# Two mixer layers with feed-forward, cross-attention, expert-choice routing and final norm

A Trainium2 kernel in raw Bass, and a series of changes to it. Each change is traced through the code, then its result is given.

The kernel runs 256 tokens of width 1024 through two mixing layers, a feed-forward, a cross-attention, 16 routed experts and a final norm. The sync queue streams weights through six SBUF slots, each refilled only after the tensor queue has counted it on `slot_used`. The tensor engine writes its products into the eight PSUM banks of `psA` and `psB`, and the scalar and vector engines evacuate them, each turned half of a normed tile being copied by one of the two. In the expert loop the seeded sums stay in `psA` across all 16 trips while `psB` serves the gate, up, turn and down steps. Named semaphores order every hand-over between queues, including which of the two readers may use a PSUM bank.

## The inputs

The reference program's inputs, by name, type and shape:

~~~text
x: float32 [1, 256, 1024]
mix_pre_g: float32 [1, 1024]
w_in: float32 [1, 1024, 7176]
b_forget: float32 [1, 8]
sgu_norm_g: float32 [1, 1024]
w_spatial: float32 [1, 8, 128, 128]
b_spatial: float32 [1, 8, 128]
w_out: float32 [1, 1024, 1024]
mix_post_g: float32 [1, 1024]
ffn_pre_g: float32 [1, 1024]
w_gate: float32 [1, 1024, 2816]
w_up: float32 [1, 1024, 2816]
w_down: float32 [1, 2816, 1024]
ffn_post_g: float32 [1, 1024]
mem_2: float32 [1, 256, 1024]
norm_mix_g_2: float32 [1, 1024]
w_in_2: float32 [1, 1024, 2064]
pool_w_2: float32 [1, 4, 64, 64]
pool_scale_2: float32 [1, 256]
mlstm_conv_w_2: float32 [1, 5, 512]
mlstm_gate_b_2: float32 [1, 16]
mlstm_norm_g_2: float32 [1, 256]
q_norm_g_2: float32 [1, 64]
k_norm_g_2: float32 [1, 64]
w_out_2: float32 [1, 1024, 1024]
norm_mem_g_2: float32 [1, 1024]
ca_wq_2: float32 [1, 1024, 512]
ca_wkv_2: float32 [1, 1024, 1024]
ca_wo_2: float32 [1, 512, 1024]
norm_ffn_g_2: float32 [1, 1024]
router_w_2: float32 [1, 1024, 16]
expert_w_gu_2: float32 [1, 16, 1024, 4096]
expert_w_down_2: float32 [1, 16, 2048, 1024]
final_norm_g_2: float32 [1024]
~~~

## The kernel

This version passes the check below. Parts that the changes do not touch are left out, as marked.

~~~python
from contextlib import ExitStack
import numpy as np
import concourse.bass as bass
from concourse import mybir
F32 = mybir.dt.float32
I32 = mybir.dt.int32
ALU = mybir.AluOpType
ACT = mybir.ActivationFunctionType
AX = mybir.AxisListType
P = 128
TOK, D = 256, 1024
TT = TOK // P
KT = D // P
NC = 512
EPS = 1e-6
NEG = -1e30
H1 = 8
DFF = 2816
FFT = DFF // P
GU = 256
N_GU = DFF // GU
ML_H, ML_D = 4, 64
AT_H, AT_KV, AT_D = 8, 2, 64
CA_H = 4
POOL_WINDOWS = (2, 4, 8, 16)
CONV = 5
NE, CAP, EFF = 16, 32, 2048
SLOTS = 6
SLOT = 4096
GU_SLOTS = D // P
DN_SLOTS = EFF // NC
E_SLOTS = GU_SLOTS + DN_SLOTS
W1 = dict(u=0, vs=1024, q=2048, k=3072, va=4096, ga=5120, gb=6144, f=7168)
W2 = dict(up=0, mq=256, mv=768, gates=1280, aq=1296, ak=1808)
VECS = [("mix_pre_g", 8), ("ffn_pre_g", 8), ("norm_mix_g_2", 8), ("norm_mem_g_2", 8),
        ("b_spatial", 8), ("mlstm_conv_w_2", CONV * 4), ("pool_scale_2", 2)]
ROW = {}
for _n, _k in VECS:
    ROW[_n] = sum(k for _, k in VECS[:len(ROW)])
NROW = sum(k for _, k in VECS)
CONSTS = [("ident", P), ("anti", P), ("le", P), ("ones", P), ("le_rev", P), ("ones2", P),
          ("neg_gt", P), ("neg_lt", P), ("sel", H1 * P), ("iota", CAP), ("cos", TT * 32), ("sin", TT * 32)]
CCOL = {}
for _n, _k in CONSTS:
    CCOL[_n] = sum(k for _, k in CONSTS[:len(CCOL)])
NCONST = sum(k for _, k in CONSTS)
def constants():
    m, n = np.arange(P)[:, None], np.arange(P)[None, :]
    c = np.zeros((P, NCONST), np.float32)
    def put(name, a):
        c[:a.shape[0], CCOL[name]:CCOL[name] + a.shape[1]] = a
# ... lines 52 to 60 left out
    put("iota", np.tile(np.arange(CAP), (P, 1)))
# ... lines 62 to 74 left out
def build(nc, A, out):
    ctx = ExitStack()
    with ctx:
        def sb(name, width, dt=F32, parts=P):
            return ctx.enter_context(nc.sbuf_tensor(name, [parts, width], dt))
        sems = {}
        def sig(name):
            if name not in sems:
                sems[name] = ctx.enter_context(nc.semaphore(name))
            return sems[name]
# ... lines 85 to 102 left out
        X = x_res[:, :].rearrange("p (t n) -> p t n", t=TT)
        XN = xn_b[:, :].rearrange("p (t n) -> p t n", t=TT)
        HT = hT_b[:, :].rearrange("p (k n) -> p k n", k=KT)
        YA = ya_b[:, :].rearrange("p (t n) -> p t n", t=TT)
        VS = vs_b[:, :].rearrange("p (t n) -> p t n", t=TT)
        SG = sb_b[:, :].rearrange("p (t n) -> p t n", t=TT)
        def C(name, w=P, parts=P, off=0):
            return cst[0:parts, CCOL[name] + off:CCOL[name] + off + w]
# ... lines 111 to 114 left out
        psA = ctx.enter_context(nc.psum_tensor("psA", [P, 4, NC], F32))
        psB = ctx.enter_context(nc.psum_tensor("psB", [P, 4, NC], F32))
        plan = []
        where = {}
        def k_major(w):
            return w.rearrange("(k p) n -> p k n", p=P)
        def add(name, pieces):
            where[name] = len(plan)
            s = slot[len(plan) % SLOTS]
            plan.append([(f(s), src) for f, src in pieces])
        def add_cols(name, w, c0, n=NC):
            src = k_major(w)
            h = KT // 2
            add(name, [(lambda s, a=a: s[:, 0:KT * n].rearrange("p (k n) -> p k n", k=KT)[:, a:a + h, :],
                        src[:, a:a + h, c0:c0 + n]) for a in (0, h)])
        def add_rows(name, w, k0, nk):
            src = k_major(w)
            h = nk // 2
            add(name, [(lambda s, a=a: s.rearrange("p (k n) -> p k n", k=4)[:, a:a + h, :],
                        src[:, k0 + a:k0 + a + h, :]) for a in (0, h)])
# ... lines 135 to 157 left out
        N_DENSE = len(plan)
        DOWN_LAST = f"down{(FFT - 1) // 4}"
        def after_slot(eng, name):
            eng.wait_ge(sig("slot_used"), where[name] + 1)
        TURNS = ("n1", "mg", "n2", "mem", "n3", "n4", "n5")
        NORMS = ("n1", "n2", "n3", "n4", "n5")
        def turn_no(tag, k):
            return TURNS.index(tag) * (KT // 2) + k + 1
        def loaded_sem(i):
            return sig(f"slot_loaded{i % SLOTS}")
        block = ctx.enter_context(nc.Block())
        @block.sync
        def _(sp):
            sp.dma_start(X, A["x"][0].rearrange("(t p) n -> p t n", p=P)).then_inc(sig("x_loaded"), 16)
            for name, n in VECS:
                v = A[name][0]
                if name == "b_spatial":
                    src = v
                elif name == "mlstm_conv_w_2":
                    src = v.rearrange("j (c p) -> (j c) p", p=P)
                else:
                    src = v.rearrange("(k p) -> k p", p=P)
                sp.dma_start(xn_b[ROW[name]:ROW[name] + n, 0:P], src).then_inc(sig("vecs_loaded"), 16)
            sp.dma_start(cst[:, :], A["consts"]).then_inc(sig("consts_loaded"), 16)
            sp.dma_start(big[:, 0:H1 * P].rearrange("p (g s) -> p g s", g=H1),
                         A["w_spatial"][0].rearrange("g t s -> t g s")).then_inc(sig("ws_loaded"), 16)
            def load(i):
                if i >= SLOTS:
                    sp.wait_ge(sig("slot_used"), i - SLOTS + 1)
                for dst, src in plan[i]:
                    sp.dma_start(dst, src).then_inc(loaded_sem(i), 16)
            for i in range(N_DENSE):
                load(i)
            with sp.Fori(0, NE) as e:
                for j in range(E_SLOTS):
                    i = N_DENSE + j
                    sp.wait_ge(sig("slot_used"), e * E_SLOTS + (i - SLOTS + 1))
                    s = slot[i % SLOTS]
                    for h in range(2):
                        if j < GU_SLOTS:
                            w = A["expert_w_gu_2"][0].rearrange("e k n -> (e k) n")
                            src = w[bass.ds(e * D + j * P, P), h * 2048:(h + 1) * 2048]
                            dst = s[:, h * 2048:(h + 1) * 2048]
                        else:
                            w = A["expert_w_down_2"][0].rearrange("e (k p) n -> (e k) p n", p=P)
                            src = w[bass.ds(e * (EFF // P) + (j - GU_SLOTS) * 4 + 2 * h, 2), :, :].rearrange("k p n -> p k n")
                            dst = s[:, h * 2048:(h + 1) * 2048].rearrange("p (k n) -> p k n", k=2)
                        sp.dma_start(dst, src).then_inc(loaded_sem(i), 16)
            sp.wait_ge(sig("y_ready"), 1)
            sp.dma_start(out[0].rearrange("(t p) n -> p t n", p=P), XN).then_inc(sig("out_stored"), 16)
            sp.wait_ge(sig("out_stored"), 16)
        QK = ya_b[:, 0:1280].rearrange("p (t h d) -> p t h d", t=TT, d=AT_D)
        AV = ya_b[:, 1280:1536].rearrange("p (t n) -> p t n", t=TT)
        UP = ya_b[:, 1536:2048].rearrange("p (t n) -> p t n", t=TT)
        YT = vs_b[:, :].rearrange("p (k n) -> p k n", k=KT)
        CQ = sb_b[:, 0:1040].rearrange("p (c n) -> p c n", c=4)
        EX = sb_b[:, 1040:1808].rearrange("p (d n) -> p d n", d=2)
        band = aux[:, 0:2048].rearrange("p (g s t) -> p g s t", g=4, s=TT)
        PD = aux[0:64, 2048:3072].rearrange("p (g t) -> p g t", g=4)
        KmT = big[:, 0:1024].rearrange("p (h n) -> p h n", h=CA_H)
        Vm = big[:, 1024:2048].rearrange("p (t n) -> p t n", t=TT)
        QM = big[:, 2048:3072].rearrange("p (c n) -> p c n", c=4)
        VM = big[:, 3072:3592].rearrange("p (t h d) -> p t h d", t=TT, d=65)
        OG = big[:, 3592:4104].rearrange("p (t n) -> p t n", t=TT)
        OM = big[:, 4104:5144].rearrange("p (h g t d) -> p h g t d", h=ML_H, g=2, d=65)
        AM = big[:, 5144:5912].rearrange("p (d n) -> p d n", d=2)
        YM = big[:, 2048:2560].rearrange("p (t n) -> p t n", t=TT)
        YSQ = big[:, 4104:4616]
        RQ = xn_b[:, 0:1280].rearrange("p (t i n) -> p t i n", t=TT, n=P)
        RT = xn_b[:, 1280:1920].rearrange("p (a h n) -> p a h n", a=2, n=32)
# ... lines 228 to 231 left out
        QC = ya_b[:, 0:1024].rearrange("p (h n) -> p h n", h=4)
        OC = ya_b[:, 1024:2048].rearrange("p (h n) -> p h n", h=4)
        P3 = sb_b[:, :].rearrange("p (h t k) -> p h t k", h=4, t=TT)
        PT3 = aux[:, 0:2048].rearrange("p (h k q) -> p h k q", h=4, k=2)
        QT = big[:, 0:2048].rearrange("p (h n) -> p h n", h=H1)
        KTt = big[:, 2048:4096].rearrange("p (h n) -> p h n", h=H1)
        VA = big[:, 4096:6144].rearrange("p (t n) -> p t n", t=TT)
        PB = aux[:, :].rearrange("p (h n) -> p h n", h=H1)
        PTb = xn_b[:, 0:1536].rearrange("p (h n) -> p h n", h=4)
        WS = big[:, 0:1024].rearrange("p (g s) -> p g s", g=H1)
        WT = big[:, 1024:2048].rearrange("p (g t) -> p g t", g=H1)
        HF = big[:, 0:FFT * TOK].rearrange("p (k n) -> p k n", k=FFT)
        MEM = vs_b[:, :].rearrange("p (t n) -> p t n", t=TT)
        MEMT = ya_b[:, :].rearrange("p (k n) -> p k n", k=KT)
        SIL = sb_b[:, 0:1024].rearrange("p (b c n) -> p b c n", b=2, c=2)
        XT = big[:, 0:KT * NE * CAP].rearrange("p (k n) -> p k n", k=KT)
        SEL = sb_b[:, 0:1024].rearrange("p (t n) -> p t n", t=TT)
        GS = sb_b[:, 1024:2048].rearrange("p (t n) -> p t n", t=TT)
        XC = ya_b[:, 0:256].rearrange("p (k n) -> p k n", k=KT)
        GSC = ya_b[:, 256:512].rearrange("p (t r n) -> p t r n", t=TT, r=4)
        GC = ya_b[:, 512:768].rearrange("p (t n) -> p t n", t=TT)
        SL = ya_b[:, 768:1280]
        HE = ya_b[:, 1280:1792]
        HTE = vs_b[:, 0:512].rearrange("p (c n) -> p c n", c=4)
        DN = vs_b[:, 512:1024]
        AFT = vs_b[0:NE, 1024:1280]
        TKW = vs_b[0:NE, 1280:1536]
        POS = vs_b[0:NE, 1536:1792]
        MSK = vs_b[0:NE, 1792:2048]
        SS, VV, RR, T_a, T_b = st[:, 0:4], st[:, 4:24], st[:, 24:44], st[:, 44:64], st[:, 64:84]
        LF = st[:, 84:100].rearrange("p (t h) -> p t h", t=TT)
        NM = st[:, 100:116]
        LS = st[:, 116:132]
        BN = st[:, 132:156].rearrange("p (t c s) -> p t c s", t=TT, c=2)
        MV = st[:, 156:160].rearrange("p (t s) -> p t s", t=TT)
        ZF = st[:, 160:192]
        ZE = st[:, 192:208]
        ZL = st[:, 208:224]
        TK8 = st[:, 224:288]
        EM = st[:, 288:304].rearrange("p (t h) -> p t h", t=TT)
        AFF = st[:, 84:116].rearrange("p (t e) -> p t e", t=TT)
        POST = st[:, 224:256].rearrange("p (t e) -> p t e", t=TT)
        c_rows = sb("c_rows", TOK, parts=H1)
        CN = c_rows[:, :]
        AR, ARR, MPN, MPNR, NMR, NMRR, MP = (gain[0:H1, i * TOK:(i + 1) * TOK] for i in range(7))
        GP = sb("GP", TT * 4 * 8)
# ... lines 278 to 281 left out
        def _(pe):
            used = [0]
            def ready(name):
                i = where[name]
                assert i == used[0], name
                pe.wait_ge(loaded_sem(i), 32 * (i // SLOTS + 1))
                return slot[i % SLOTS]
            def done(ins):
                used[0] += 1
                ins.then_inc(sig("slot_used"), 1)
                return ins
            def cols_of(name, n=NC):
                return ready(name).rearrange("p (k n) -> p k n", k=KT)
            def wait_h(tag, k):
                b = k // 2
                pe.wait_ge(sig("hT_act"), TURNS.index(tag) * 2 + b // 2 + 1)
                if b > 0:
                    pe.wait_ge(sig("hT_dve"), TURNS.index(tag) * 2 + (b - 1) // 2 + 1)
            def transposes(tag, src, made=None):
                for t in range(TT):
                    if made is None:
                        pe.wait_ge(sig("rows_normed"), NORMS.index(tag) * TT + t + 1)
                    else:
                        pe.wait_ge(sig(made[0]), made[1])
                    for k in range(KT):
                        ins = pe.transpose(psB[:, k // 2, (k % 2) * TOK + t * P:(k % 2) * TOK + (t + 1) * P],
                                           src[:, t, k * P:(k + 1) * P], ident)
                        if t == TT - 1 and k % 2 == 1:
                            ins.then_inc(sig("turned"), 1)
            def tok_major(pair, w, src=HT, tag=None):
                for t in range(TT):
                    for k in range(KT):
                        if tag and t == 0:
                            wait_h(tag, k)
                        ins = pe.matmul(psA[:, 2 * pair + t, :], src[:, k, t * P:(t + 1) * P], w[:, k, :],
                                        start=(k == 0), stop=(k == KT - 1))
                return ins
            def feat_major(pair, w, src=HT, tag=None, n=4):
                for f in range(n):
                    for k in range(KT):
                        if tag and f == 0:
                            wait_h(tag, k)
                        ins = pe.matmul(psA[:, 2 * pair + f // 2, (f % 2) * TOK:(f % 2 + 1) * TOK],
                                        w[:, k, f * P:(f + 1) * P], src[:, k, :],
                                        start=(k == 0), stop=(k == KT - 1))
                return ins
            pe.wait_ge(sig("consts_loaded"), 16)
            pe.wait_ge(sig("vecs_loaded"), 16 * len(VECS))
            pe.transpose(psA[:, 0, 0:NROW], xn_b[0:NROW, 0:P], C("ident", NROW, NROW)).then_inc(sig("cols_tr"), 1)
            pe.wait_ge(sig("ws_loaded"), 16)
            for g in range(H1):
                ins = pe.transpose(psA[:, 2 + g // 4, (g % 4) * P:(g % 4 + 1) * P], WS[:, g, :], ident)
            ins.then_inc(sig("ws_tr"), 1)
            transposes("n1", XN)
            pe.wait_ge(sig("cols_ready"), 1)
            done(tok_major(0, cols_of("vs0"), tag="n1"))
            pe.wait_ge(sig("wT_ready"), 1)
            done(tok_major(1, cols_of("vs1")))
            pe.wait_ge(sig("small_loaded"), 16 * 9)
            for t in range(TT):
                for k in range(KT):
                    ins = pe.matmul(psB[:, 0, t * 8:(t + 1) * 8], HT[:, k, t * P:(t + 1) * P],
                                    wf[:, k * 8:(k + 1) * 8], start=(k == 0), stop=(k == KT - 1))
            ins.then_inc(sig("f_mm"), 1)
            for c in range(2):
                pe.wait_ge(sig("vs_gelu"), c + 1)
                done(tok_major(c, cols_of(f"u{c}")))
            pe.wait_ge(sig("logf_ready"), 1)
            pe.matmul(psB[0:8, 0, 0:TOK], LF[:, 0, :], cst[:, CCOL["le"]:CCOL["le"] + TOK], start=True, stop=False)
            pe.matmul(psB[0:8, 0, P:TOK], LF[:, 1, :], C("le"), start=False, stop=True).then_inc(sig("c_mm"), 1)
            pe.wait_ge(sig("vln_ready"), TT)
            pe.wait_ge(sig("c_ready"), 1)
            for t in range(TT):
                for g in range(H1):
                    ins = pe.matmul(psB[:, 2 * t + g // 4, (g % 4) * P:(g % 4 + 1) * P], WT[:, g, :],
                                    VS[:, t, g * P:(g + 1) * P], start=True, stop=True)
                ins.then_inc(sig("mix_mm"), 1)
            for c in range(2):
                pe.wait_ge(sig("u_gelu"), c + 1)
                done(tok_major(c, cols_of(f"ga{c}")))
# ... lines 362 to 367 left out
            def scores1(grp):
                for b in range(4):
                    h = 4 * grp + b
                    if grp == 0:
                        pe.wait_ge(sig("ya_mix"), TT)
                        pe.wait_ge(sig("k_ready"), 1)
                        pe.wait_ge(sig("q_ready"), 1)
                    else:
                        pe.wait_ge(sig("p1_exp"), 4)
                        pe.wait_ge(sig("k_ready"), 2)
                    for t in range(TT):
                        n = (t + 1) * P
                        o = t * P
                        pe.matmul(psB[:, b, o:o + n], QT[:, h, t * P:(t + 1) * P], KTt[:, h, 0:n], start=True, stop=False)
                        pe.matmul(psB[:, b, o:o + n], C("sel", P, H1, h * P), CN[:, 0:n], start=False, stop=False)
                        ins = pe.matmul(psB[:, b, o + t * P:o + n], ident, C("neg_gt"), start=False, stop=True)
                ins.then_inc(sig("s1_mm"), 1)
            def turn1(grp):
                pe.wait_ge(sig("p1_exp"), 8)
                if grp == 1:
                    pe.wait_ge(sig("pt1_ready"), 1)
                    pe.wait_ge(sig("yb_ready"), 1)
                for b in range(4):
                    h = 4 * grp + b
                    for j in range(3):
                        ins = pe.transpose(psB[:, b, j * P:(j + 1) * P], PB[:, h, j * P:(j + 1) * P], ident)
                ins.then_inc(sig("pt1_tr"), 1)
            def values1(grp):
                pe.wait_ge(sig("pt1_ready"), grp + 1)
                for b in range(4):
                    h = 4 * grp + b
                    o = (b % 2) * TOK
                    v = [VA[:, t, h * P:(h + 1) * P] for t in range(TT)]
                    pe.matmul(psB[:, b // 2, o:o + P], PTb[:, b, 0:P], v[0], start=True, stop=True)
                    pe.matmul(psB[:, b // 2, o + P:o + 2 * P], PTb[:, b, P:2 * P], v[0], start=True, stop=False)
                    ins = pe.matmul(psB[:, b // 2, o + P:o + 2 * P], PTb[:, b, 2 * P:3 * P], v[1], start=False, stop=True)
                ins.then_inc(sig("pv1_mm"), 1)
# ... lines 405 to 579 left out
            for h in range(CA_H):
                for t in range(TT):
                    ins = pe.matmul(psB[:, h, t * TOK:(t + 1) * TOK], QC[:, h, t * P:(t + 1) * P], KmT[:, h, :],
                                    start=True, stop=True)
            ins.then_inc(sig("s3_mm"), 1)
            for h in range(CA_H):
                pe.wait_ge(sig("p3_ready"), h + 1)
                for t in range(TT):
                    for k in range(2):
                        ins = pe.transpose(psB[:, h, k * TOK + t * P:k * TOK + (t + 1) * P],
                                           P3[:, h, t, k * P:(k + 1) * P], ident)
                ins.then_inc(sig("pt3_tr"), 1)
            for h in range(CA_H):
# ... lines 593 to 599 left out
            for t in range(TT):
                for c in range(2):
                    for k in range(4):
                        ins = pe.matmul(psA[:, 2 * c + t, :], OC[:, k, t * P:(t + 1) * P], w[:, k, c * NC:(c + 1) * NC],
                                        start=(k == 0), stop=(k == 3))
            done(ins)
            assert used[0] == N_DENSE
            transposes("n5", XN)
            pe.wait_ge(sig("x4_ready"), 1)
            for t in range(TT):
                for c in range(2):
                    ins = pe.matmul(psA[:, 2 * c + t, :], ident, X[:, t, c * NC:(c + 1) * NC], start=True, stop=True,
                                    skip_group_check=True)
            ins.then_inc(sig("sums"), 1)
            wait_h("n5", KT - 1)
            for t in range(TT):
                for k in range(KT):
                    ins = pe.matmul(psB[:, 0, t * NE:(t + 1) * NE], HT[:, k, t * P:(t + 1) * P],
                                    wr2[:, k * NE:(k + 1) * NE], start=(k == 0), stop=(k == KT - 1))
            ins.then_inc(sig("router_mm"), 1)
            pe.wait_ge(sig("aff_ready"), 1)
            for t in range(TT):
                ins = pe.transpose(psB[0:NE, 1, t * P:(t + 1) * P], AFF[:, t, :], ident)
            ins.then_inc(sig("aff_tr"), 1)
            pe.wait_ge(sig("pos_ready"), 1)
            for t in range(TT):
                ins = pe.transpose(psB[:, 2, t * NE:(t + 1) * NE], POS[:, t * P:(t + 1) * P], C("ident", NE, NE))
            ins.then_inc(sig("pos_tr"), 1)
            pe.wait_ge(sig("sel_ready"), 1)
# ... lines 629 to 636 left out
            with pe.Fori(0, NE) as e:
                pe.wait_ge(sig("e_gsc"), e + 1)
                for t in range(TT):
                    ins = pe.matmul(psB[:, 3, t * P:(t + 1) * P], GSC[:, t, :, :].rearrange("p r n -> p (r n)"), ident,
                                    start=True, stop=True)
                ins.then_inc(sig("e_gc_mm"), 1)
                pe.wait_ge(sig("e_xc"), e + 1)
                for k in range(GU_SLOTS):
                    i = N_DENSE + k
                    pe.wait_ge(loaded_sem(i), e * (32 * E_SLOTS // SLOTS) + 32 * (i // SLOTS + 1))
                    for o in range(2):
                        for j in range(4):
                            ins = pe.matmul(psB[32 * j:32 * j + 32, o, :], XC[:, k, :],
                                            slot[i % SLOTS][:, o * EFF + j * NC:o * EFF + (j + 1) * NC],
                                            start=(k == 0), stop=(k == GU_SLOTS - 1), skip_group_check=True)
                    ins.then_inc(sig("slot_used"), 1)
                pe.wait_ge(sig("e_he"), e + 1)
                pe.wait_ge(sig("e_gc"), e + 1)
                for c in range(4):
                    ins = pe.transpose(psB[:, 3, c * P:(c + 1) * P], HE[:, c * P:(c + 1) * P], ident)
                ins.then_inc(sig("e_he_tr"), 1)
                pe.wait_ge(sig("e_hte"), e + 1)
                for j in range(DN_SLOTS):
                    i = N_DENSE + GU_SLOTS + j
                    pe.wait_ge(loaded_sem(i), e * (32 * E_SLOTS // SLOTS) + 32 * (i // SLOTS + 1))
                    for c2 in range(2):
                        for n in range(2):
                            for r in range(2):
                                c = 2 * c2 + r
                                g = 2 * n + r
                                ins = pe.matmul(psB[32 * g:32 * g + 32, 2, :], HTE[:, c, 32 * j:32 * j + 32],
                                                slot[i % SLOTS][:, c * D + n * NC:c * D + (n + 1) * NC],
                                                start=(j == 0 and c2 == 0), stop=(j == DN_SLOTS - 1 and c2 == 1),
                                                skip_group_check=True)
                    ins.then_inc(sig("slot_used"), 1)
                pe.wait_ge(sig("e_dn"), e + 1)
                for n in range(2):
                    for t in range(TT):
                        ins = pe.matmul(psA[:, 2 * n + t, :], GC[64 * n:64 * n + 64, t, :], DN[64 * n:64 * n + 64, :],
                                        start=False, stop=True, skip_group_check=True)
                ins.then_inc(sig("sums"), 1)
        @block.scalar
        def _(act):
            a = nc.scalar
            def hT_copies(tag, row, dst, scaled=True):
                for b in range(0, 4, 2):
                    act.wait_ge(sig("turned"), turn_no(tag, b))
                    for k in (2 * b, 2 * b + 1):
                        src = psB[:, b, (k % 2) * TOK:(k % 2 + 1) * TOK]
                        if scaled:
                            ins = a.activation(dst[:, k, :], src, ACT.Copy, scale=cols[:, row + k:row + k + 1])
                        else:
                            ins = a.copy(dst[:, k, :], src)
                    ins.then_inc(sig("hT_act"), 1)
            def square(tag, src):
                ins = a.activation(XN[:, 0, :], src, ACT.Square, accum_out=SS[:, 0:1])
                ins.then_inc(sig("squares"), 1)
            act.wait_ge(sig("x_loaded"), 16)
            act.wait_ge(sig("cols_tr"), 1)
            square("n1", X[:, 0, :])
            act.wait_ge(sig("cols_ready"), 1)
            hT_copies("n1", ROW["mix_pre_g"], HT)
            for c in range(2):
                after_slot(act, f"vs{c}")
                a.activation(VS[:, :, c * NC:(c + 1) * NC], psA[:, 2 * c:2 * c + 2, :], ACT.Gelu_apprx_tanh).then_inc(sig("vs_gelu"), 1)
            act.wait_ge(sig("z1_ready"), 1)
            a.activation(ZE[:, :], ZE[:, :], ACT.Exp, scale=-1.0).then_inc(sig("z1_exp"), 1)
            act.wait_ge(sig("z1_exp"), 1)
            a.activation(ZL[:, :], ZE[:, :], ACT.Ln, bias=1.0).then_inc(sig("z1_ln"), 1)
            for c in range(2):
                after_slot(act, f"u{c}")
                a.activation(YA[:, :, c * NC:(c + 1) * NC], psA[:, 2 * c:2 * c + 2, :], ACT.Gelu_apprx_tanh).then_inc(sig("u_gelu"), 1)
            for c in range(2):
                after_slot(act, f"ga{c}")
                a.activation(SG[:, :, c * NC:(c + 1) * NC], psA[:, 2 * c:2 * c + 2, :], ACT.Sigmoid).then_inc(sig("ga_sig"), 1)
            for c in range(2):
                after_slot(act, f"k{c}")
# ... lines 714 to 723 left out
            for grp in range(2):
                if grp == 1:
                    after_slot(act, "gb1")
                    act.wait_ge(sig("yag_ready"), 2)
                    a.activation(SG[:, :, NC:2 * NC], psA[:, 2:4, :], ACT.Sigmoid).then_inc(sig("gb_sig"), 1)
                    act.wait_ge(sig("pv1_mm"), 1)
                act.wait_ge(sig("pt1_tr"), grp + 1)
                a.copy(PTb[:, :, :], psB[:, :, 0:3 * P]).then_inc(sig("pt1_ready"), 1)
                if grp == 0:
                    after_slot(act, "gb0")
                    act.wait_ge(sig("yag_ready"), 2)
                    a.activation(SG[:, :, 0:NC], psA[:, 0:2, :], ACT.Sigmoid).then_inc(sig("gb_sig"), 1)
            hT_copies("mg", 0, HT, scaled=False)
            for c in range(2):
                after_slot(act, f"wout{c}")
                for t in range(TT):
                    ins = a.activation(junkA[:, :], psA[:, 2 * c + t, :], ACT.Square, accum_out=SS[:, 2 * c + t:2 * c + t + 1])
                    ins.then_inc(sig("post_squares"), 1)
                    act.wait_ge(sig("post_squares"), 2 * c + t + 1)
            act.wait_ge(sig("x1_ready"), 1)
            square("n2", X[:, 0, :])
# ... lines 745 to 755 left out
            for i in range(4):
                a.activation(junkA[:, :], psA[:, i, :], ACT.Square, accum_out=SS[:, i:i + 1]).then_inc(sig("post_squares"), 1)
                act.wait_ge(sig("post_squares"), 4 + i + 1)
            after_slot(act, "wkv0")
            a.copy(KmT, psB[:, 0:2, :].rearrange("p b (f n) -> p (b f) n", f=2)).then_inc(sig("mk_ready"), 1)
# ... lines 761 to 831 left out
            square("n4", X[:, 0, :])
            hT_copies("n4", ROW["norm_mem_g_2"], HT)
            after_slot(act, "wq")
            a.copy(QC, psA[:, 0:2, :].rearrange("p b (f n) -> p (b f) n", f=2)).then_inc(sig("qc_ready"), 1)
# ... lines 836 to 851 left out
            for t in range(TT):
                ins = a.activation(AFF[:, t, :], psB[:, 0, t * NE:(t + 1) * NE], ACT.Exp, bias=T_a[:, t:t + 1],
                                   accum_out=T_b[:, t:t + 1])
            ins.then_inc(sig("aff_exp"), 1)
            for k in range(1, KT, 2):
                act.wait_ge(sig("xt_mm"), k + 1)
                act.wait_ge(sig("xt_ready"), k)
                a.copy(XT[:, k, :], psB[:, k % 2, :]).then_inc(sig("xt_ready"), 1)
            with act.Fori(0, NE) as e:
                act.wait_ge(sig("slot_used"), e * E_SLOTS + (N_DENSE + GU_SLOTS))
                a.activation(SL, psB[:, 0, :], ACT.Silu).then_inc(sig("e_sl"), 1)
                act.wait_ge(sig("e_he_tr"), e + 1)
                a.copy(HTE, psB[:, 3, :].rearrange("p (c n) -> p c n", c=4)).then_inc(sig("e_hte"), 1)
            act.wait_ge(sig("sums"), NE + 1)
            for i in range(4):
                a.activation(junkA[:, :], psA[:, i, :], ACT.Square, accum_out=SS[:, i:i + 1]).then_inc(sig("post_squares"), 1)
                act.wait_ge(sig("post_squares"), 8 + i + 1)
        @block.gpsimd
        def _(pool):
            pool.dma_start(brow[:, 0:8], A["b_forget"].to_broadcast([P, 8])).then_inc(sig("small_loaded"), 16)
            pool.dma_start(wf[:, :].rearrange("p (k n) -> p k n", k=KT), k_major(w_in)[:, :, W1["f"]:W1["f"] + 8]).then_inc(sig("small_loaded"), 16)
            pool.dma_start(gain[:, 0:D], A["sgu_norm_g"].to_broadcast([P, D])).then_inc(sig("sgu_g_loaded"), 16)
            pool.dma_start(gain[:, D:2 * D], A["mix_post_g"].to_broadcast([P, D])).then_inc(sig("post1_g_loaded"), 16)
            pool.dma_start(gb_bc, A["mlstm_gate_b_2"].to_broadcast([P, 16])).then_inc(sig("small_loaded"), 16)
            pool.dma_start(mg_bc, A["mlstm_norm_g_2"].to_broadcast([P, 256])).then_inc(sig("small_loaded"), 16)
            pool.dma_start(qg_bc, A["q_norm_g_2"].to_broadcast([P, 64])).then_inc(sig("small_loaded"), 16)
            pool.dma_start(kg_bc, A["k_norm_g_2"].to_broadcast([P, 64])).then_inc(sig("small_loaded"), 16)
            pool.dma_start(wg2[:, :].rearrange("p (k n) -> p k n", k=KT), k_major(w_in2)[:, :, W2["gates"]:W2["gates"] + 16]).then_inc(sig("small_loaded"), 16)
            pool.dma_start(wr2[:, :].rearrange("p (k n) -> p k n", k=KT), k_major(A["router_w_2"][0])).then_inc(sig("small_loaded"), 16)
            pool.dma_start(pw[:, :].rearrange("p (g n) -> p g n", g=4), A["pool_w_2"][0].rearrange("g c n -> c g n")).then_inc(sig("small_loaded"), 16)
            pool.wait_ge(sig("vln_ready"), TT)
            pool.dma_start(gain[:, 0:D], A["ffn_post_g"].to_broadcast([P, D])).then_inc(sig("post2_g_loaded"), 16)
            pool.wait_ge(sig("mix_mm"), TT)
            pool.dma_start(MEM, A["mem_2"][0].rearrange("(t p) n -> p t n", p=P)).then_inc(sig("mem_loaded"), 16)
            pool.wait_ge(sig("pt1_tr"), 2)
            pool.dma_start(aux[:, 0:2048], A["band"]).then_inc(sig("band_loaded"), 16)
            pool.wait_ge(sig("x3_ready"), 2)
            pool.dma_start(gain[:, D:2 * D], A["norm_ffn_g_2"].to_broadcast([P, D])).then_inc(sig("ffn2_g_loaded"), 16)
            pool.dma_start(gain[:, 0:D], A["final_norm_g_2"].rearrange("(a n) -> a n", a=1).to_broadcast([P, D])).then_inc(sig("final_g_loaded"), 16)
        @block.vector
        def _(dve):
            v = nc.vector
            chain = [0]
            def link(ins):
                chain[0] += 1
                ins.then_inc(sig("dve_chain"), 1)
                dve.wait_ge(sig("dve_chain"), chain[0])
            def rsqrt(dst, src, n):
                y, t = dst, T_b[:, 0:n]
                link(v.tensor_scalar(y.bitcast(I32), src.bitcast(I32), 1, None, ALU.logical_shift_right))
                link(v.tensor_scalar(y.bitcast(I32), y.bitcast(I32), -1.0, 1597463007.0, ALU.mult, ALU.add))
                for _ in range(3):
                    link(v.scalar_tensor_tensor(t, y, -0.5, y, ALU.mult, ALU.mult))
                    link(v.tensor_tensor(t, t, src, ALU.mult))
                    link(v.scalar_tensor_tensor(y, t, 1.5, y, ALU.add, ALU.mult))
            def norm_rows(tag, gain_row=None):
                link(v.tensor_tensor_reduce(XN[:, 1, :], X[:, 1, :], X[:, 1, :], 1.0, 0.0, ALU.mult, ALU.add, SS[:, 1:2]))
                dve.wait_ge(sig("squares"), NORMS.index(tag) + 1)
                link(v.tensor_scalar(VV[:, 0:2], SS[:, 0:2], 1.0 / D, EPS, ALU.mult, ALU.add))
                rsqrt(RR[:, 0:2], VV[:, 0:2], 2)
                for t in range(TT):
                    if gain_row is None:
                        ins = v.tensor_scalar(XN[:, t, :], X[:, t, :], RR[:, t:t + 1], None, ALU.mult)
                    else:
                        ins = v.scalar_tensor_tensor(XN[:, t, :], X[:, t, :], RR[:, t:t + 1], gain_row, ALU.mult, ALU.mult)
                    ins.then_inc(sig("rows_normed"), 1)
            def hT_copies(tag, row, dst, scaled=True):
                for b in range(1, 4, 2):
                    dve.wait_ge(sig("turned"), turn_no(tag, b))
                    for k in (2 * b, 2 * b + 1):
                        src = psB[:, b, (k % 2) * TOK:(k % 2 + 1) * TOK]
                        if scaled:
                            ins = v.tensor_scalar(dst[:, k, :], src, cols[:, row + k:row + k + 1], None, ALU.mult)
                        else:
                            ins = v.tensor_copy(dst[:, k, :], src)
                    ins.then_inc(sig("hT_dve"), 1)
            def post_norm(n, g, halves, loaded, done_name):
                dve.wait_ge(sig(loaded), 16)
                for c in range(2):
                    after_slot(dve, halves[c])
                    for t in range(TT):
                        dve.wait_ge(sig("post_squares"), 4 * (n - 1) + 2 * c + t + 1)
                        ins = v.tensor_tensor(XN[:, t, c * NC:(c + 1) * NC], psA[:, 2 * c + t, :], g[:, c * NC:(c + 1) * NC], ALU.mult)
                link(v.tensor_tensor(VV[:, 0:2], SS[:, 0:2], SS[:, 2:4], ALU.add))
                ins2 = v.tensor_scalar(VV[:, 0:2], VV[:, 0:2], 1.0 / D, EPS, ALU.mult, ALU.add)
                link(ins2)
                rsqrt(RR[:, 0:2], VV[:, 0:2], 2)
                for t in range(TT):
                    ins = v.scalar_tensor_tensor(X[:, t, :], XN[:, t, :], RR[:, t:t + 1], X[:, t, :], ALU.mult, ALU.add)
                ins.then_inc(sig(done_name), 1)
                dve.wait_ge(sig(done_name), 1)
            link(v.memset(GP[:, :], 0.0))
            dve.wait_ge(sig("consts_loaded"), 16)
            dve.wait_ge(sig("cols_tr"), 1)
            v.tensor_copy(cols[:, :], psA[:, 0, 0:NROW]).then_inc(sig("cols_ready"), 1)
            dve.wait_ge(sig("x_loaded"), 16)
            norm_rows("n1")
            dve.wait_ge(sig("ws_tr"), 1)
            v.tensor_tensor(WT, psA[:, 2:4, :].rearrange("p b (g t) -> p (b g) t", g=4),
                            C("le").rearrange("p (a t) -> p a t", a=1).to_broadcast([P, H1, P]), ALU.mult).then_inc(sig("wT_ready"), 1)
            dve.wait_ge(sig("cols_ready"), 1)
            hT_copies("n1", ROW["mix_pre_g"], HT)
            dve.wait_ge(sig("vs_gelu"), 2)
            for t in range(TT):
                for c in range(2):
                    ins = v.bn_stats(BN[:, t, c, :], VS[:, t, c * NC:(c + 1) * NC])
            link(ins)
            for t in range(TT):
# ... lines 960 to 996 left out
            def max1(grp):
                dve.wait_ge(sig("s1_mm"), grp + 1)
                for t in range(TT):
                    ins = v.tensor_reduce(NM[:, 8 * t + 4 * grp:8 * t + 4 * grp + 4], psB[:, :, t * P:t * P + (t + 1) * P], AX.X, ALU.max, negate=True)
                ins.then_inc(sig("nm1_ready"), 1)
            def copy_va(c):
                after_slot(dve, f"va{c}")
                v.tensor_copy(VA[:, :, c * NC:(c + 1) * NC], psA[:, 2 * c:2 * c + 2, :]).then_inc(sig("va_ready"), 1)
            max1(0)
            copy_va(0)
# ... lines 1007 to 1142 left out
            def softmax_rows(name, pname, grp, n_before, Pv, scale):
                dve.wait_ge(sig(f"{name}_mm"), grp + 1)
                mx = T_a[:, 0:8]
                link(v.tensor_reduce(mx, psB[:, :, :].rearrange("p b (t k) -> p (b t) k", t=TT), AX.X, ALU.max))
                v.tensor_scalar(NM[:, 0:8], mx, -scale, None, ALU.mult).then_inc(sig(f"nm{name[1]}_ready"), 1)
                for i in range(4):
                    dve.wait_ge(sig(f"{pname}_exp"), n_before + i + 1)
                    link(v.reciprocal(T_b[:, 2 * i:2 * i + 2], LS[:, 2 * i:2 * i + 2]))
                    v.tensor_scalar(Pv[:, i, 0, :], Pv[:, i, 0, :], T_b[:, 2 * i:2 * i + 1], None, ALU.mult)
                    v.tensor_scalar(Pv[:, i, 1, :], Pv[:, i, 1, :], T_b[:, 2 * i + 1:2 * i + 2], None, ALU.mult).then_inc(sig(f"{pname}_ready"), 1)
# ... lines 1153 to 1171 left out
            dve.wait_ge(sig("router_mm"), 1)
            v.tensor_reduce(T_a[:, 0:2], psB[:, 0, 0:2 * NE].rearrange("p (t e) -> p t e", t=TT), AX.X, ALU.max, negate=True).then_inc(sig("lg_ready"), 1)
            dve.wait_ge(sig("aff_exp"), 1)
            link(v.reciprocal(T_a[:, 4:6], T_b[:, 0:2]))
            v.tensor_tensor(AFF, AFF, T_a[:, 4:6].rearrange("p (t a) -> p t a", a=1).to_broadcast([P, TT, NE]), ALU.mult).then_inc(sig("aff_ready"), 1)
            dve.wait_ge(sig("aff_tr"), 1)
            link(v.tensor_copy(AFT, psB[0:NE, 1, 0:TOK]))
            src = AFT
            for r in range(CAP // 8):
# ... lines 1181 to 1187 left out
            dve.wait_ge(sig("pos_tr"), 1)
            link(v.tensor_copy(POST.rearrange("p t e -> p (t e)"), psB[:, 2, 0:2 * NE]))
            for t in range(TT):
                se = SEL[:, t, :].rearrange("p (e s) -> p e s", s=CAP)
                ins = (v.tensor_tensor(se, POST[:, t, :].rearrange("p (e a) -> p e a", a=1).to_broadcast([P, NE, CAP]),
                                     C("iota", CAP).rearrange("p (a s) -> p a s", a=1).to_broadcast([P, NE, CAP]), ALU.is_equal))
            ins.then_inc(sig("sel_ready"), 1)
            dve.wait_ge(sig("sel_ready"), 1)
            for t in range(TT):
                se = SEL[:, t, :].rearrange("p (e s) -> p e s", s=CAP)
                ge = GS[:, t, :].rearrange("p (e s) -> p e s", s=CAP)
                link(v.tensor_tensor(ge, se, AFF[:, t, :].rearrange("p (e a) -> p e a", a=1).to_broadcast([P, NE, CAP]), ALU.mult))
            for k in range(0, KT, 2):
                dve.wait_ge(sig("xt_mm"), k + 1)
                if k:
                    dve.wait_ge(sig("xt_ready"), k)
                v.tensor_copy(XT[:, k, :], psB[:, k % 2, :]).then_inc(sig("xt_ready"), 1)
            dve.wait_ge(sig("xt_ready"), KT)
            with dve.Fori(0, NE) as e:
                for t in range(TT):
                    ins = v.tensor_copy(GSC[:, t, :, :], GS[:, t, bass.ds(e * CAP, CAP)].rearrange("p (a s) -> p a s", a=1).to_broadcast([P, 4, CAP]))
                ins.then_inc(sig("e_gsc"), 1)
                dve.wait_ge(sig("slot_used"), e * E_SLOTS + N_DENSE - DN_SLOTS)
                v.tensor_copy(XC, XT[:, :, bass.ds(e * CAP, CAP)]).then_inc(sig("e_xc"), 1)
                dve.wait_ge(sig("e_gc_mm"), e + 1)
                dve.wait_ge(sig("sums"), e + 1)
                v.tensor_copy(GC.rearrange("p t n -> p (t n)"), psB[:, 3, 0:TOK]).then_inc(sig("e_gc"), 1)
                dve.wait_ge(sig("e_sl"), e + 1)
                v.tensor_tensor(HE, SL, psB[:, 1, :], ALU.mult).then_inc(sig("e_he"), 1)
                dve.wait_ge(sig("slot_used"), e * E_SLOTS + (N_DENSE + E_SLOTS))
                v.tensor_copy(DN, psB[:, 2, :]).then_inc(sig("e_dn"), 1)
            dve.wait_ge(sig("sums"), NE + 1)
            dve.wait_ge(sig("final_g_loaded"), 16)
            for c in range(2):
                for t in range(TT):
                    dve.wait_ge(sig("post_squares"), 8 + 2 * c + t + 1)
                    v.tensor_tensor(XN[:, t, c * NC:(c + 1) * NC], psA[:, 2 * c + t, :], gain[:, c * NC:(c + 1) * NC], ALU.mult)
            link(v.tensor_tensor(VV[:, 0:2], SS[:, 0:2], SS[:, 2:4], ALU.add))
            link(v.tensor_scalar(VV[:, 0:2], VV[:, 0:2], 1.0 / D, EPS, ALU.mult, ALU.add))
            rsqrt(RR[:, 0:2], VV[:, 0:2], 2)
            for t in range(TT):
                ins = v.tensor_scalar(XN[:, t, :], XN[:, t, :], RR[:, t:t + 1], None, ALU.mult)
            ins.then_inc(sig("y_ready"), 1)
_INS = ["x", "mix_pre_g", "w_in", "b_forget", "sgu_norm_g", "w_spatial", "b_spatial", "w_out", "mix_post_g",
        "ffn_pre_g", "w_gate", "w_up", "w_down", "ffn_post_g", "mem_2", "norm_mix_g_2", "w_in_2", "pool_w_2",
        "pool_scale_2", "mlstm_conv_w_2", "mlstm_gate_b_2", "mlstm_norm_g_2", "q_norm_g_2", "k_norm_g_2",
        "w_out_2", "norm_mem_g_2", "ca_wq_2", "ca_wkv_2", "ca_wo_2", "norm_ffn_g_2", "router_w_2",
        "expert_w_gu_2", "expert_w_down_2", "final_norm_g_2"]
def kernel(**inputs):
# ... lines 1237 to 1241 left out
    for name, a in [(n, inputs[n]) for n in _INS] + [("consts", consts), ("band", band)]:
        a = np.ascontiguousarray(a)
        arrays[f"in_{name}_dram"] = a
        aps[name] = nc.dram_tensor(f"in_{name}_dram", a.shape, mybir.dt.from_np(a.dtype), kind="ExternalInput").ap()
    out = nc.dram_tensor("out_0_dram", (1, TOK, D), F32, kind="ExternalOutput").ap()
# ... lines 1247 to 1250 left out
~~~

## The check

Each version is built for the chip and then run in the instruction-level simulator with its race detector on. The run must end, and the outputs must be finite and agree with the reference within bounds. A version can fail by a data race (a PSUM bank conflict among them), a semaphore race, a deadlock, NaN or inf, wrong values, a read of memory that it has not written, or a refusal by the build. The simulator fills memory that was never written with NaN and refuses most reads of bytes that still belong to an earlier tile.

## Change 1, to the kernel above

~~~diff
--- before.py
+++ after.py
@@ -608,9 +608,8 @@
             pe.wait_ge(sig("x4_ready"), 1)
             for t in range(TT):
                 for c in range(2):
-                    ins = pe.matmul(psA[:, 2 * c + t, :], ident, X[:, t, c * NC:(c + 1) * NC], start=True, stop=True,
-                                    skip_group_check=True)
-            ins.then_inc(sig("sums"), 1)
+                    pe.matmul(psA[:, 2 * c + t, :], ident, X[:, t, c * NC:(c + 1) * NC], start=True, stop=True,
+                              skip_group_check=True)
             wait_h("n5", KT - 1)
             for t in range(TT):
                 for k in range(KT):
@@ -674,7 +673,7 @@
                     for t in range(TT):
                         ins = pe.matmul(psA[:, 2 * n + t, :], GC[64 * n:64 * n + 64, t, :], DN[64 * n:64 * n + 64, :],
                                         start=False, stop=True, skip_group_check=True)
-                ins.then_inc(sig("sums"), 1)
+                ins.then_inc(sig("e_comb_mm"), 1)
         @block.scalar
         def _(act):
             a = nc.scalar
@@ -862,7 +861,7 @@
                 a.activation(SL, psB[:, 0, :], ACT.Silu).then_inc(sig("e_sl"), 1)
                 act.wait_ge(sig("e_he_tr"), e + 1)
                 a.copy(HTE, psB[:, 3, :].rearrange("p (c n) -> p c n", c=4)).then_inc(sig("e_hte"), 1)
-            act.wait_ge(sig("sums"), NE + 1)
+            act.wait_ge(sig("e_comb_mm"), NE)
             for i in range(4):
                 a.activation(junkA[:, :], psA[:, i, :], ACT.Square, accum_out=SS[:, i:i + 1]).then_inc(sig("post_squares"), 1)
                 act.wait_ge(sig("post_squares"), 8 + i + 1)
@@ -930,8 +929,8 @@
                 for c in range(2):
                     after_slot(dve, halves[c])
                     for t in range(TT):
-                        dve.wait_ge(sig("post_squares"), 4 * (n - 1) + 2 * c + t + 1)
                         ins = v.tensor_tensor(XN[:, t, c * NC:(c + 1) * NC], psA[:, 2 * c + t, :], g[:, c * NC:(c + 1) * NC], ALU.mult)
+                dve.wait_ge(sig("post_squares"), 4 * n)
                 link(v.tensor_tensor(VV[:, 0:2], SS[:, 0:2], SS[:, 2:4], ALU.add))
                 ins2 = v.tensor_scalar(VV[:, 0:2], VV[:, 0:2], 1.0 / D, EPS, ALU.mult, ALU.add)
                 link(ins2)
@@ -1204,24 +1203,25 @@
                 v.tensor_copy(XT[:, k, :], psB[:, k % 2, :]).then_inc(sig("xt_ready"), 1)
             dve.wait_ge(sig("xt_ready"), KT)
             with dve.Fori(0, NE) as e:
+                dve.wait_ge(sig("e_gc_mm"), e)
                 for t in range(TT):
                     ins = v.tensor_copy(GSC[:, t, :, :], GS[:, t, bass.ds(e * CAP, CAP)].rearrange("p (a s) -> p a s", a=1).to_broadcast([P, 4, CAP]))
                 ins.then_inc(sig("e_gsc"), 1)
                 dve.wait_ge(sig("slot_used"), e * E_SLOTS + N_DENSE - DN_SLOTS)
                 v.tensor_copy(XC, XT[:, :, bass.ds(e * CAP, CAP)]).then_inc(sig("e_xc"), 1)
                 dve.wait_ge(sig("e_gc_mm"), e + 1)
-                dve.wait_ge(sig("sums"), e + 1)
+                dve.wait_ge(sig("e_comb_mm"), e)
                 v.tensor_copy(GC.rearrange("p t n -> p (t n)"), psB[:, 3, 0:TOK]).then_inc(sig("e_gc"), 1)
                 dve.wait_ge(sig("e_sl"), e + 1)
                 v.tensor_tensor(HE, SL, psB[:, 1, :], ALU.mult).then_inc(sig("e_he"), 1)
                 dve.wait_ge(sig("slot_used"), e * E_SLOTS + (N_DENSE + E_SLOTS))
                 v.tensor_copy(DN, psB[:, 2, :]).then_inc(sig("e_dn"), 1)
-            dve.wait_ge(sig("sums"), NE + 1)
+            dve.wait_ge(sig("e_comb_mm"), NE)
             dve.wait_ge(sig("final_g_loaded"), 16)
             for c in range(2):
                 for t in range(TT):
-                    dve.wait_ge(sig("post_squares"), 8 + 2 * c + t + 1)
                     v.tensor_tensor(XN[:, t, c * NC:(c + 1) * NC], psA[:, 2 * c + t, :], gain[:, c * NC:(c + 1) * NC], ALU.mult)
+            dve.wait_ge(sig("post_squares"), 12)
             link(v.tensor_tensor(VV[:, 0:2], SS[:, 0:2], SS[:, 2:4], ALU.add))
             link(v.tensor_scalar(VV[:, 0:2], VV[:, 0:2], 1.0 / D, EPS, ALU.mult, ALU.add))
             rsqrt(RR[:, 0:2], VV[:, 0:2], 2)
~~~

The change retires `sums` for `e_comb_mm`, counted only by the combine matmuls, adds an `e_gc_mm` wait before `GSC` is rewritten, and replaces the per-tile `post_squares` waits in `post_norm` and the tail by one wait after the products. Two things are to be checked: whether Square and product reads never meet in one `psA` bank, and whether `e_comb_mm` counts keep `GC` intact until the combine has read it.

In `post_norm` the vector engine's product reads `psA[:, 2 * c + t, :]` after `dve.wait_ge(sig(loaded), 16)`, which counts a gain load, and `after_slot(dve, halves[c])`, which counts `slot_used`, raised by the tensor queue. On the scalar queue `after_slot(act, f"wout{c}")` waits for `slot_used` too, and its Square reads the same `psA[:, 2 * c + t, :]`. With n = 1 and c = t = 0 both read bank 0 on 128 partitions. The wait for `4 * n` = 4 on `post_squares` stands behind all four products, so no line puts the first product after the first Square, or the Square after the product. The Trainium skill's page "PSUM — Partial Sum Buffer" counts two engines reading one bank and quadrant together as a collision.

`e_comb_mm` rises by 1 per trip on the last combine matmul, and trip `e` waits for `e` before writing `GC`, so combines 0 to e-1 are over and `GC` is safe. The tail products have the same fault, but they stand behind the expert loop, so `post_norm` meets it first.

Verdict: it fails with a data race.

Result: the version failed with a data race.

~~~text
PsumBankConflict: PSUM bank conflict (core 0): Activation READ(psA) and the earlier DVE READ(psA) both use PSUM bank 0, partitions 0-31, and nothing orders them: the earlier instruction is DVE instruction #99 and engine Activation is only synchronized with DVE instructions through #98. Two engines may not access one 2048-byte PSUM bank within the same 32-partition quadrant at the same time, reads included and whether or not their bytes overlap (here partitions 0-127 on DVE and 0-127 on Activation): the bank is one single-ported RAM per partition and the hardware does not arbitrate. On trn2 the NEFF runs to completion and NRT reports TRAINIUM_NC_ERROR_TYPE_PSUM_COLLISION (NRT_EXEC_COMPLETED_WITH_ERR, code 1004), a colliding read can return corrupted data and a colliding Activation or DVE write is mostly dropped; measured for every pairing of a PE write, an Activation read or write and a DVE read or write in one block, clean across quadrants and across banks. Order the two with a semaphore wait, or put them on different banks. (neuron-cc's scheduler fences such pairs, in a pass concourse does not run; Tile serializes the accesses to each PSUM bank.)
[cut]
~~~

## Change 2, to the kernel above

~~~diff
--- before.py
+++ after.py
@@ -691,8 +691,16 @@
             def square(tag, src):
                 ins = a.activation(XN[:, 0, :], src, ACT.Square, accum_out=SS[:, 0:1])
                 ins.then_inc(sig("squares"), 1)
-            act.wait_ge(sig("x_loaded"), 16)
-            act.wait_ge(sig("cols_tr"), 1)
+            for name, n in VECS:
+                vec = A[name][0]
+                if name == "b_spatial":
+                    src = vec
+                elif name == "mlstm_conv_w_2":
+                    src = vec.rearrange("j (c p) -> (j c) p", p=P)
+                else:
+                    src = vec.rearrange("(k p) -> k p", p=P)
+                act.dma_start(aux[ROW[name]:ROW[name] + n, 0:P], src).then_inc(sig("vecs_loaded"), 16)
+            act.wait_ge(sig("x0_loaded"), 16)
             square("n1", X[:, 0, :])
             act.wait_ge(sig("cols_ready"), 1)
             hT_copies("n1", ROW["mix_pre_g"], HT)
~~~

The change has the scalar queue load the vectors into `aux` with increments of `vecs_loaded`, and puts a wait on `x0_loaded` in place of those on `x_loaded` and `cols_tr` before the first `square`. Two things are to be checked: whether some instruction raises `x0_loaded` to 16, and whether the `xn_b` rows have landed before the `cols_tr` transpose reads them and stay unwritten until it finishes.

The load of `X` ends in `.then_inc(sig("x_loaded"), 16)`, and the diff's own loads raise `vecs_loaded`. Neither raises `x0_loaded`, so the load of `X` no longer releases the first `square`. A stall there shows only after the other queues have run as far as they can, and the seven new loads are issued before that wait.

`VECS` has 7 entries. The sync queue's loads into `xn_b` add 7 x 16 = 112 to `vecs_loaded`, and the scalar queue's loads into `aux` add another 112. The tensor queue still waits for `16 * len(VECS)` = 112 out of 224, as its second wait, before transposing `xn_b[0:NROW, 0:P]`, 62 rows. Nothing orders the two queues' loads. Seven scalar loads alone make 112, as do four scalar and three sync loads, so the wait can pass while `xn_b` rows are still in flight.

Those rows have also lost their guard: `square` writes `XN[:, 0, :]`, columns 0 to 1023 of `xn_b`, without the `cols_tr` wait. That write stands behind `x0_loaded`, so the ambiguous count is met first.

Verdict: it fails with a semaphore race.

Result: the version failed with a semaphore race.

~~~text
SemaphoreRace: PE (I-389) waits for semaphore $101 vecs_loaded >= 112, which can be met by Activation (I-2272) (incremented it to 16), SP (I-53) (incremented it to 32), Activation (I-2273) (incremented it to 48), SP (I-54) (incremented it to 64), Activation (I-2274) (incremented it to 80), SP (I-55) (incremented it to 96), Activation (I-2275) (incremented it to 112) and also by SP (I-56) (incremented it to 128), Activation (I-2276) (incremented it to 144), SP (I-57) (incremented it to 160), Activation (I-2277) (incremented it to 176), SP (I-58) (incremented it to 192), Activation (I-2278) (incremented it to 208), SP (I-59) (incremented it to 224): on hardware the wait may pass after either.
~~~

## Change 3, to the kernel above

~~~diff
--- before.py
+++ after.py
@@ -335,7 +335,10 @@
             transposes("n1", XN)
             pe.wait_ge(sig("cols_ready"), 1)
             done(tok_major(0, cols_of("vs0"), tag="n1"))
-            pe.wait_ge(sig("wT_ready"), 1)
+            pe.wait_ge(sig("ws_loaded"), 16)
+            for g in range(H1):
+                ins = pe.transpose(psB[:, 2 + g // 4, (g % 4) * P:(g % 4 + 1) * P], WS[:, g, :], ident)
+            ins.then_inc(sig("ws_tr"), 1)
             done(tok_major(1, cols_of("vs1")))
             pe.wait_ge(sig("small_loaded"), 16 * 9)
             for t in range(TT):
~~~

The change replaces the tensor queue's `wT_ready` wait before `vs1` by a second set of `WS` transposes, into `psB` banks 2 and 3, with another `ws_tr` increment. Two things are to be checked: whether the vector engine's read of `psA[:, 2:4]` into `WT` finishes before `tok_major(1, ...)` writes those banks, and whether the `hT_copies` reads of `psB` banks 2 and 3 end before these transposes.

On the vector queue the product that reads `psA[:, 2:4, :]` into `WT` precedes `hT_copies("n1", ROW["mix_pre_g"], HT)`, whose two passes, b = 1 and b = 3, raise `hT_dve` to 1 and 2. On the tensor queue `tok_major(0, cols_of("vs0"), tag="n1")` calls `wait_h` for k = 0 to 7; at k = 6, b = 3, it demands `hT_dve` of (3 - 1) // 2 + 1 = 2. The Trainium skill's PSUM page calls the VectorE queue strict FIFO, so a count of 2 puts the `WT` product behind it. `tok_major(1, ...)`, which writes banks 2 and 3 of `psA`, is queued after `vs0`.

The copies read `psB` bank 2 on the scalar engine (b = 2, `hT_act` to 2) and bank 3 on the vector engine (b = 3, `hT_dve` to 2). `wait_h` at k = 6 demands 2 of each, so both reads are over before `vs0` ends and the new transposes write those banks. The extra increment takes `ws_tr` to 2; the vector wait for 1 was met by the first set, before `hT_dve` could rise. `ws_loaded` already stands at 16.

Verdict: it passes the check.

Result: the version passed the check.

## Change 4, to the kernel above

~~~diff
--- before.py
+++ after.py
@@ -608,9 +608,8 @@
             pe.wait_ge(sig("x4_ready"), 1)
             for t in range(TT):
                 for c in range(2):
-                    ins = pe.matmul(psA[:, 2 * c + t, :], ident, X[:, t, c * NC:(c + 1) * NC], start=True, stop=True,
-                                    skip_group_check=True)
-            ins.then_inc(sig("sums"), 1)
+                    pe.matmul(psA[:, 2 * c + t, :], ident, X[:, t, c * NC:(c + 1) * NC], start=True, stop=True,
+                              skip_group_check=True)
             wait_h("n5", KT - 1)
             for t in range(TT):
                 for k in range(KT):
@@ -674,7 +673,7 @@
                     for t in range(TT):
                         ins = pe.matmul(psA[:, 2 * n + t, :], GC[64 * n:64 * n + 64, t, :], DN[64 * n:64 * n + 64, :],
                                         start=False, stop=True, skip_group_check=True)
-                ins.then_inc(sig("sums"), 1)
+                ins.then_inc(sig("e_comb_mm"), 1)
         @block.scalar
         def _(act):
             a = nc.scalar
@@ -862,7 +861,7 @@
                 a.activation(SL, psB[:, 0, :], ACT.Silu).then_inc(sig("e_sl"), 1)
                 act.wait_ge(sig("e_he_tr"), e + 1)
                 a.copy(HTE, psB[:, 3, :].rearrange("p (c n) -> p c n", c=4)).then_inc(sig("e_hte"), 1)
-            act.wait_ge(sig("sums"), NE + 1)
+            act.wait_ge(sig("e_comb_mm"), NE)
             for i in range(4):
                 a.activation(junkA[:, :], psA[:, i, :], ACT.Square, accum_out=SS[:, i:i + 1]).then_inc(sig("post_squares"), 1)
                 act.wait_ge(sig("post_squares"), 8 + i + 1)
@@ -1204,19 +1203,20 @@
                 v.tensor_copy(XT[:, k, :], psB[:, k % 2, :]).then_inc(sig("xt_ready"), 1)
             dve.wait_ge(sig("xt_ready"), KT)
             with dve.Fori(0, NE) as e:
+                dve.wait_ge(sig("e_gc_mm"), e)
                 for t in range(TT):
                     ins = v.tensor_copy(GSC[:, t, :, :], GS[:, t, bass.ds(e * CAP, CAP)].rearrange("p (a s) -> p a s", a=1).to_broadcast([P, 4, CAP]))
                 ins.then_inc(sig("e_gsc"), 1)
                 dve.wait_ge(sig("slot_used"), e * E_SLOTS + N_DENSE - DN_SLOTS)
                 v.tensor_copy(XC, XT[:, :, bass.ds(e * CAP, CAP)]).then_inc(sig("e_xc"), 1)
                 dve.wait_ge(sig("e_gc_mm"), e + 1)
-                dve.wait_ge(sig("sums"), e + 1)
+                dve.wait_ge(sig("e_comb_mm"), e)
                 v.tensor_copy(GC.rearrange("p t n -> p (t n)"), psB[:, 3, 0:TOK]).then_inc(sig("e_gc"), 1)
                 dve.wait_ge(sig("e_sl"), e + 1)
                 v.tensor_tensor(HE, SL, psB[:, 1, :], ALU.mult).then_inc(sig("e_he"), 1)
                 dve.wait_ge(sig("slot_used"), e * E_SLOTS + (N_DENSE + E_SLOTS))
                 v.tensor_copy(DN, psB[:, 2, :]).then_inc(sig("e_dn"), 1)
-            dve.wait_ge(sig("sums"), NE + 1)
+            dve.wait_ge(sig("e_comb_mm"), NE)
             dve.wait_ge(sig("final_g_loaded"), 16)
             for c in range(2):
                 for t in range(TT):
~~~

The change drops the `sums` increment after the seed matmuls, has the combine matmuls count on `e_comb_mm`, shifts the waits to `e` and `NE`, and adds an `e_gc_mm` wait before `GSC` is rewritten. Two things are to be checked: whether `e_comb_mm` at `e` orders each `GC` overwrite after the previous combine, and whether `e_comb_mm` at `NE` orders the tail's `psA` reads after every seed and combine matmul.

The last of a trip's four combine matmuls, which read `GC` and `DN`, raises `e_comb_mm` by 1. Trip `e` on the vector queue waits for `e` just before `v.tensor_copy(GC.rearrange("p t n -> p (t n)"), psB[:, 3, 0:TOK])`. The Trainium skill's TensorE page says matmuls finish in program order, so a count of `e` means combines 0 to e-1 have read `GC`. In trip 0 the wait asks for 0, and the wait for `e + 1` = 1 on `e_gc_mm` in front of it still places the write after all earlier tensor work. No circle arises: combine e-1 needs `e_dn` at `e`, which the vector queue gave at the end of trip e-1. The added wait for `e` on `e_gc_mm` was already met in that trip.

The four seed matmuls stand in front of the tensor queue's expert loop, and trip 15 takes `e_comb_mm` to 16. Both tail waits ask for `NE` = 16, so 4 seeds and 64 combine matmuls are over when `psA` is read. The per-bank `post_squares` waits of 9 to 12 still put each product behind its Square.

Verdict: it passes the check.

Result: the version passed the check.
